# A change to a kernel

A Trainium2 kernel in Tile. Each change is traced through the code before it is run; then its result is given, and at the end why.

## The inputs

From the reference program:

~~~python
D_MODEL = 2048
BATCH = 1
SEQ = 256
DEPTH = 1
GRID_W = 64
CTX_LEN = 256
MIX_WIDTH = D_MODEL
POOL_WIDTH = MIX_WIDTH // 2
POOL_WINDOWS = (2, 4, 8, 16)
N_POOL_GROUPS = len(POOL_WINDOWS)
POOL_GROUP = POOL_WIDTH // N_POOL_GROUPS
MLSTM_WIDTH = MIX_WIDTH - POOL_WIDTH
MLSTM_HEADS = 4
MLSTM_HEAD_DIM = MLSTM_WIDTH // MLSTM_HEADS
CHUNK = 64
QK_CONV = 3
N_GROUPS = 4
EXPERTS_PER_GROUP = 8
N_EXPERTS = N_GROUPS * EXPERTS_PER_GROUP
TOP_K = 2
D_EXPERT = 512
EPS = 1e-6
Q0 = POOL_WIDTH
O0 = Q0 + MLSTM_WIDTH
K0 = O0 + MLSTM_WIDTH
V0 = K0 + MLSTM_WIDTH
G0 = V0 + MLSTM_WIDTH
IN_COLS = G0 + 4 * MLSTM_HEADS
kernel_name = "hymba_pool_mlstm_hmoe_dit_layer"
_drawn_inputs = setup_inputs
def setup_inputs(seed: int = 0) -> dict:
    key = jax.random.key(seed)
    ks = jax.random.split(key, 24)
    nrm = lambda k, s: jax.random.normal(k, s, jnp.float32)
    D = D_MODEL
    fb = jnp.linspace(3.0, 6.0, MLSTM_HEADS)
    zb = jnp.zeros((MLSTM_HEADS,), jnp.float32)
    gate_base = jnp.stack([zb, fb, zb, fb])
    return {
        "x": nrm(ks[0], (BATCH, SEQ, D)),
        "c": nrm(ks[1], (BATCH, D)),
        "ctx": nrm(ks[2], (BATCH, CTX_LEN, D)),
        "c_ctx": nrm(ks[3], (D,)),
        "w_mod": nrm(ks[4], (DEPTH, D, 6 * D)) * (0.5 * D ** -0.5),
        "b_mod": 0.02 * nrm(ks[5], (DEPTH, 6 * D)),
        "norm1_g": 1.0 + 0.02 * nrm(ks[6], (DEPTH, D)),
        "w_in": nrm(ks[7], (DEPTH, D, IN_COLS)) * D ** -0.5,
        "w_conv_q": nrm(ks[8], (DEPTH, QK_CONV, MLSTM_WIDTH)) * QK_CONV ** -0.5,
        "w_conv_k": nrm(ks[9], (DEPTH, QK_CONV, MLSTM_WIDTH)) * QK_CONV ** -0.5,
        "gate_bias": gate_base + 0.1 * nrm(ks[10], (DEPTH, 4, MLSTM_HEADS)),
        "head_norm_g": 1.0 + 0.02 * nrm(ks[11], (DEPTH, MLSTM_WIDTH)),
        "w_pool": nrm(ks[12], (DEPTH, N_POOL_GROUPS, POOL_GROUP, POOL_GROUP)) * POOL_GROUP ** -0.5,
        "pool_scale": 1.0 + 0.02 * nrm(ks[13], (DEPTH, POOL_WIDTH)),
        "w_out": nrm(ks[14], (DEPTH, MIX_WIDTH, D)) * MIX_WIDTH ** -0.5,
        "norm2_g": 1.0 + 0.02 * nrm(ks[15], (DEPTH, D)),
        "w_group": nrm(ks[16], (DEPTH, D, N_GROUPS)) * D ** -0.5,
        "b_group": 0.01 * nrm(ks[17], (DEPTH, N_GROUPS)),
        "w_router": nrm(ks[18], (DEPTH, D, N_EXPERTS)) * D ** -0.5,
        "b_router": 0.01 * nrm(ks[19], (DEPTH, N_EXPERTS)),
        "w1": nrm(ks[20], (DEPTH, N_EXPERTS, D, D_EXPERT)) * D ** -0.5,
        "w3": nrm(ks[21], (DEPTH, N_EXPERTS, D, D_EXPERT)) * D ** -0.5,
        "w2": nrm(ks[22], (DEPTH, N_EXPERTS, D_EXPERT, D)) * D_EXPERT ** -0.5,
        "final_g": 1.0 + 0.02 * nrm(ks[23], (D,)),
    }
def setup_inputs(seed=0):
    import zlib
    import numpy as np
    out = dict(_drawn_inputs(seed))
    spreads = {}
    factors = {'norm1_g': 8.0,
     'head_norm_g': 181.076,
     'pool_scale': 19.667,
     'norm2_g': 13.294,
     'b_group': 33.815,
     'b_router': 31.329,
     'final_g': 25.056,
     'ctx': 3.344,
     'c_ctx': 8.0,
     'w_conv_q': 8.0,
     'w_conv_k': 5.008}
    for name, (base, spread) in spreads.items():
        noise = np.random.default_rng([zlib.crc32(name.encode()), seed]).standard_normal(out[name].shape)
        drawn = base * np.exp(spread * noise) if base else spread * noise
        out[name] = __import__('jax').numpy.asarray(drawn.astype(out[name].dtype))
    for name, factor in factors.items():
        out[name] = (out[name] * factor).astype(out[name].dtype)
    return out
~~~

## The kernel

This version passes the check below. Parts that the changes do not touch are left out, as marked.

~~~python
from contextlib import ExitStack
import numpy as np
import concourse.bass as bass
import concourse.tile as tile
from concourse import mybir
from concourse._compat import with_exitstack
F32 = mybir.dt.float32
F32R = mybir.dt.float32r
I32 = mybir.dt.int32
AF = mybir.ActivationFunctionType
OP = mybir.AluOpType
D = 2048
T = 256
KT = 16
# ... lines 15 to 17 left out
NG = 4
EPG = 8
# ... lines 20 to 24 left out
Q0, O0, K0, V0, G0 = 1024, 2048, 3072, 4096, 5120
NEG = -1e30
# ... lines 27 to 34 stand in the diff
    a[:, C_ID:C_ID + 128] = np.eye(128)
    a[:, C_MF:C_MF + 128] = np.where(i[:, None] <= i[None, :], 0.0, NEG)
    a[:, C_MB:C_MB + 128] = np.where(i[:, None] >= i[None, :], 0.0, NEG)
    a[:, C_UT:C_UT + 128] = i[:, None] < i[None, :]
# ... lines 39 to 45 stand in the diff
    a[:, C_ONE] = 1.0
    a[:, C_IOTA:C_IOTA + 32] = np.arange(32)
    a[:, C_TIE:C_TIE + 4] = np.arange(4, 0, -1)
    a[:, C_TIE + 4:C_TIE + 12] = np.arange(8, 0, -1)
    rows = T // GRID
    p = np.zeros((len(WINDOWS), T, T), np.float64)
    for g, w in enumerate(WINDOWS):
        def box(n):
            m = np.zeros((n, n))
            for t in range(n):
                lo, hi = max(t - w // 2, 0), min(t - w // 2 + w, n)
# ... lines 57 to 62 left out
def hymba_kernel(ctx: ExitStack, tc: tile.TileContext, x, c, ctx_in, c_ctx, w_mod, b_mod, norm1_g, w_in,
                 w_conv_q, w_conv_k, gate_bias, head_norm_g, w_pool, pool_scale, w_out, norm2_g,
                 w_group, b_group, w_router, b_router, w1, w3, w2, final_g, const_a, const_p, out, dbg=None):
    nc = tc.nc
    x, ctx_in, out = x[0], ctx_in[0], out[0]
    w_mod, w_in, w_out = w_mod[0], w_in[0], w_out[0]
    w1, w3, w2 = w1[0], w3[0], w2[0]
    big = ctx.enter_context(tc.tile_pool(name="big", bufs=N_SLOTS))
    cst = ctx.enter_context(tc.tile_pool(name="cst", bufs=1))
# ... lines 72 to 77 left out
    def slot(shape, dt=F32, name="s"):
        n = int(np.prod(shape[1:]))
        assert n <= SLOT
        return big.tile(shape, dt, name=nm(name), tag="slot")
    def ps(shape=(128, 512), name="ps"):
        return psp.tile(list(shape), F32, name=nm(name), tag="ps")
# ... lines 84 to 86 left out
    def small(shape, name, dt=F32, bufs=None):
        tag = GROUP.get(name, name)
        if tag in SIZES:
            bufs = SIZES[tag][1]
        return sml.tile(shape, dt, name=nm(name), tag=tag, **({} if bufs is None else {"bufs": bufs}))
    def dump(name, ap):
        if dbg is not None and name in dbg:
            nc.gpsimd.dma_start(dbg[name], ap)
    act, dve, pe = nc.scalar, nc.vector, nc.tensor
    def mm(out_, lhsT, rhs, start, stop, **kw):
        pe.matmul(out_, lhsT, rhs, start=start, stop=stop, **kw)
    copy_turn = [0]
    def copy(dst, src):
        copy_turn[0] ^= 1
        if copy_turn[0]:
            act.activation(dst, src, AF.Copy)
        else:
            dve.tensor_copy(dst, src)
    def rsqrt(dst, v, w, scale):
        p = v.shape[0]
        a = small([128, 16], "rs_a")[:p, :w]
        b = small([128, 16], "rs_b")[:p, :w]
        dve.tensor_scalar(a, v, scale, EPS, op0=OP.mult, op1=OP.add)
        act.activation(b, a, AF.Sqrt)
        dve.reciprocal(dst, b)
        dve.tensor_tensor(b, dst, dst, op=OP.mult)
        dve.tensor_tensor(b, b, a, op=OP.mult)
        dve.tensor_scalar(b, b, -0.5, 1.5, op0=OP.mult, op1=OP.add)
# ... lines 115 to 126 stand in the diff
            b = seen[kind] = seen.get(kind, -1) + 1
            jobs.append(("in", n, kind, b))
    jobs.append(("pool",))
    for half in range(2):
        if half:
            jobs.append(("join",))
        for cb in range(4):
            for kq in range(2):
                jobs.append(("out", half, cb, kq))
            if half and cb:
                jobs.append(("route", cb - 1))
    N_GROUPS_OF = {"k": 4, "v": 4, "q": 2, "o": 2, "p": 2}
    def groups(job):
        if job[0] == "in":
# ... lines 141 to 146 stand in the diff
        for n in range(4):
            da += [("da", ch, n, kq) for kq in range(4)] + [("df", ch, n)]
# ... lines 149 to 162 stand in the diff
                items.append((t, 0, ("split",) + after[job]))
            for gi in range(groups(job)):
                items.append((t, 1, job + (gi,)))
                t += weight(job)
# ... lines 167 to 177 stand in the diff
        items.sort(key=lambda v: v[:2])
        plan += [v[2] for v in items]
    plan.append(("route", 3, 0))
    stream, tiles, index, issued = [], {}, {}, [0]
    def add_load(key, src):
# ... lines 183 to 196 stand in the diff
            add_load(op, w_out[r0:r0 + 512, cb * 512:cb * 512 + 512].rearrange("(k p) f -> p k f", p=128))
    for g in range(8):
        for jq in range(4):
            for wi, w in ((0, w1), (1, w3)):
# ... lines 201 to 206 stand in the diff
                         .rearrange("p (b d) -> p b d", d=512))
# ... lines 208 to 214 stand in the diff
    def get(key, depth):
        ahead(index[key] + max(depth, 1))
        return tiles.pop(key)
    xt = []
# ... lines 219 to 223 left out
    ca = cst.tile([128, C_N], F32, name="ca")
    nc.scalar.dma_start(ca, const_a)
    ident = ca[:, C_ID:C_ID + 128]
    one = ca[:, C_ONE:C_ONE + 1]
    ones = one.to_broadcast([128, 128])
# ... lines 229 to 238 left out
    nc.scalar.dma_start(prm[96:128], b_mod[0, 3 * D:5 * D].rearrange("(j p) -> j p", p=128))
    pre = slot([128, 3, 512], name="pre")
    scol = pre[:, 0, :].rearrange("p (k m) -> p k m", m=32)
# ... lines 242 to 248 stand in the diff
    dve.memset(gbc, 0.0)
    for g, base in enumerate((0, 64, 32, 96)):
        nc.gpsimd.dma_start(gbc[base:base + 4, :], gate_bias[0, g].rearrange("(h o) -> h o", o=1))
    pj = cst.tile([128, 3, KT], F32, name="pj")
    nc.gpsimd.dma_start(pj[:, 0, :], norm2_g[0].rearrange("(p k) -> p k", k=KT))
    nc.gpsimd.dma_start(pj[:, 1:3, :], b_mod[0, 3 * D:5 * D].rearrange("(c p k) -> p c k", p=128, k=KT))
    rb = cst.tile([128, 36], F32, name="rb")
    nc.gpsimd.dma_start(rb[:, 0:4], b_group.to_broadcast([128, 4]))
    nc.gpsimd.dma_start(rb[:, 4:36], b_router.to_broadcast([128, 32]))
    sc1 = cst.tile([128, KT], F32, name="sc1")
    act.activation(scol[:, :, 0:2], cc, AF.Silu)
# ... lines 260 to 271 stand in the diff
    dve.tensor_copy(pcol, pcol_ps[:, 0:128])
    for j in range(KT):
# ... lines 274 to 280 stand in the diff
    act.activation(gwh, gwr, AF.Copy)
    dve.tensor_tensor(gwl, gwr, gwh.bitcast(F32), op=OP.subtract)
    Acol = cst.tile([128, KT, 2], F32, name="Acol")
    Bcol = cst.tile([128, KT, 2], F32, name="Bcol")
    A2 = cst.tile([128, KT], F32, name="A2")
    B2 = cst.tile([128, KT], F32, name="B2")
    A2p = cst.tile([128, KT], F32, name="A2p")
    B2p = cst.tile([128, KT], F32, name="B2p")
    gbc_t, open_ps, open_da = {}, {}, {}
    xh, xl = {}, {}
    RING = 15
    def do_pa(ch, n, kq):
        if kq == 0:
# ... lines 294 to 327 stand in the diff
        if kq == 0:
            open_da[ch, n] = small([128, 512], "da")
        a = open_da[ch, n]
        if (ch, n) in ON_POOL:
# ... lines 332 to 345 left out
    def do_df(ch, n):
        a = open_da.pop((ch, n))
        js = slice(4 * n, 4 * n + 4)
        if ch in (3, 4):
# ... lines 350 to 365 left out
        else:
# ... lines 367 to 369 left out
            o = ps(name="adab")
            mm(o, ones, a, True, True)
            gs = gbc_t[ch][:, n * 512:n * 512 + 512]
            dve.tensor_tensor(gs, gs, o, op=OP.add)
# ... lines 374 to 384 stand in the diff
            for i, (a, b) in enumerate(((sh, mh), (sh, ml), (sl, mh))):
                mm(out_, a(k), b(k), first and k == 0 and i == 0, last and k == nk - 1 and i == 2)
    acc, done = {}, set()
    def accumulate(n, dst, src, turn):
# ... lines 389 to 395 left out
    def do_in(n, kind, b, gi):
        hi, lo = parts_of["in", n, kind, b]
        p = ps(name="p" + kind)
        if kind == "k":
            if (kind, b) not in acc:
# ... lines 401 to 413 stand in the diff
                    acc[kind, r] = slot([128, 2, NH, HA], name="vacc")
                    nc.gpsimd.memset(acc[kind, r][:, :, :, HD:HA], 1.0)
                accumulate(n, acc[kind, r][:, tt % 2, 2 * b:2 * b + 2, 0:HD],
                           p.rearrange("p (h d) -> p h d", d=HD), tt)
            else:
                if kind not in acc:
                    acc[kind] = slot([128, 2, 1024], name=kind + "acc")
                accumulate(n, acc[kind][:, tt, 512 * b:512 * b + 512], p, tt)
        if gi == N_GROUPS_OF[kind] - 1:
            parts_of.pop(("in", n, kind, b))
# ... lines 424 to 431 stand in the diff
    def do_pool(gi):
        if gi == 0:
            pool_s["m"] = slot([128, NG, 2, 256], name="pm")
# ... lines 435 to 438 left out
        ct = gi % 8
# ... lines 440 to 456 left out
    def to_cat(half, ct, src, scale):
        hi, lo = cat[half]
        act.activation(hi[:, ct, :], src, AF.Copy, scale=scale)
        dve.scalar_tensor_tensor(lo[:, ct, :], src, scale, hi[:, ct, :].bitcast(F32), op0=OP.mult, op1=OP.subtract)
    hb = {}
    sq = cst.tile([128, 2, 4], F32, name="sq")
    def do_out(half, cb, kq, gi):
        hi, lo = parts_of["out", half, cb, kq]
        ch_, cl_ = cat[half]
        tt = gi
# ... lines 467 to 488 left out
    sc = cst.tile([64, 8], F32, name="sc")
# ... lines 490 to 495 left out
    def until(*key):
        while key not in done:
            yield
# ... lines 499 to 501 left out
        act.activation(dst, src, AF.Copy, scale=wcol(1))
# ... lines 503 to 505 left out
    def mlstm():
# ... lines 507 to 548 left out
        act.activation(A, A, AF.Exp, bias=sc[:, 3:4])
# ... lines 550 to 555 left out
        for step in range(2):
            for rs, rev in ((fw, False), (bw, True)):
                tl = 1 - step if rev else step
                cs = slice(128 * tl, 128 * tl + 128)
# ... lines 560 to 571 left out
        for tl in range(2):
            cs = slice(128 * tl, 128 * tl + 128)
            act.activation(WI[:, cs], M[:, cs], AF.Exp, scale=-1.0, bias=mi[:, tl:tl + 1])
        dve.tensor_tensor(FL, B, M, op=OP.add)
        act.activation(FL, FL, AF.Exp, scale=-1.0)
        yield
        cps = ps(name="cols")
        for i, src in enumerate((A[:, 0:128], A[:, 128:256], R[:, 0:128], R[:, 128:256], RX,
                                 WI[:, 0:128], WI[:, 128:256], FL[:, 0:128])):
# ... lines 581 to 587 left out
        dve.tensor_copy(cols[:, 8, :], cps2[:, 0:64])
        yield
# ... lines 590 to 602 stand in the diff
            for u in range(2):
                for tt in range(2):
                    pe.transpose(p[:, 256 * u + 128 * tt:256 * u + 128 * tt + 128],
                                 acc["q"][:, tt, 128 * (2 * c2 + u):128 * (2 * c2 + u) + 128], ident)
# ... lines 607 to 611 left out
        for ct in range(8):
# ... lines 613 to 617 left out
        for lt in range(2):
            for c4 in range(2):
                p = ps(name="kt")
                for u in range(4):
                    pe.transpose(p[:, 128 * u:128 * u + 128],
# ... lines 623 to 629 stand in the diff
            vw = slot([128, 2, NH, HA], name="vw")
            for lt in range(2):
# ... lines 632 to 637 left out
                    p = ps(name="pc")
# ... lines 639 to 727 left out
        for ct in range(8):
            p = ps(name="mt")
            for tt in range(2):
# ... lines 731 to 736 stand in the diff
            p = ps(name="ht")
            for u in range(2):
                j = 4 * cb + jj + u
# ... lines 740 to 752 left out
    def do_join():
        for _ in side:
            pass
        wr = slot([128, KT, 36], name="wr")
        nc.gpsimd.dma_start(wr[:, :, 0:4], w_group[0].rearrange("(j p) f -> p j f", p=128))
# ... lines 758 to 763 stand in the diff
            next(side, None)
        elif kind == "split":
# ... lines 766 to 770 left out
        elif kind == "route":
            do_route(a[0])
# ... lines 773 to 788 stand in the diff
    dump("L", L.rearrange("p a b -> p (a b)"))
    def bc(ap, n):
        return ap[:, :, None].to_broadcast([128, 2, n])
# ... lines 792 to 794 left out
        dve.tensor_reduce(mx, v, axis=mybir.AxisListType.X, op=OP.max)
        dve.tensor_tensor(s, v, bc(mx, n), op=OP.is_equal)
        dve.tensor_tensor(s, s, tie[:, None, :].to_broadcast([128, 2, n]), op=OP.mult)
        dve.tensor_reduce(t, s, axis=mybir.AxisListType.X, op=OP.max)
        dve.tensor_tensor(oh, s, bc(t, n), op=OP.is_equal)
    rt = cst.tile([128, 2, 40], F32, name="rt")
    gmx, m1, m2, sg, se, pg, w1c, w2c = (cst.tile([128, 2], F32, name=f"rt{i}") for i in range(8))
    goh, e1, e2 = rt[:, :, 0:4], rt[:, :, 4:12], rt[:, :, 12:20]
# ... lines 803 to 811 stand in the diff
                          L[:, tt, 4:36].rearrange("p (g e) -> p g e", e=EPG),
                          goh[:, tt, :, None].to_broadcast([128, NG, EPG]), op=OP.mult)
    dve.tensor_reduce(s8.rearrange("p t (e o) -> p t e o", o=1),
                      t32.rearrange("p t (g e) -> p t e g", e=EPG), axis=mybir.AxisListType.X, op=OP.add)
    tie8 = ca[:, C_TIE + 4:C_TIE + 12]
# ... lines 817 to 858 stand in the diff
    dve.tensor_reduce(ovs, ov, axis=mybir.AxisListType.XY, op=OP.add)
    dve.tensor_tensor(ov, ov, cw, op=OP.mult)
    ovp = ps(name="ovp")
# ... lines 862 to 899 stand in the diff
                ws = [get(("w13", g, jq, wi, e), RING) for e in range(4)]
                for u in range(4):
                    j = 4 * jq + u
# ... lines 903 to 908 left out
        p = ps(name="het")
        for k in range(4):
# ... lines 911 to 932 stand in the diff
        with drm as dp:
            ovd = dp.tile([NE, 128, 2], F32, name="ovd")
            nc.sync.dma_start(ovd.rearrange("e p t -> p t e"), ov)
            fT = [slot([128, 8, 256], name="fT") for _ in range(2)]
            for tt in range(2):
                hr = slot([128, D], name="hr")
                dve.tensor_scalar(hr, hb[tt], rstd2[:, tt:tt + 1], None, op0=OP.mult)
                for j in range(KT):
                    p = ps(name="oht")
                    pe.transpose(p[:, 0:128], hr[:, j:D:KT], ident)
                    act.activation(fT[j // 8][:, j % 8, 128 * tt:128 * tt + 128], p[:, 0:128], AF.Identity,
                                   scale=A2p[:, j:j + 1], bias=B2p[:, j:j + 1])
            with tc.For_i(0, NE, 1) as ev:
                wcol = small([128, 2], "wcol")
                nc.sync.dma_start(wcol, ovd[bass.ds(ev, 1)].rearrange("o p t -> p (o t)"))
                hp = [[ps(name="oh") for _ in range(2)] for _ in range(2)]
                for wi, w in ((0, w1), (1, w3)):
                    for jq in range(4):
                        wt = slot([128, 4, 512], name="ow")
                        nc.sync.dma_start(wt, w[bass.ds(ev, 1)].rearrange("o (p k) f -> p (o k) f", k=KT)
                                          [:, 4 * jq:4 * jq + 4, :])
                        for u in range(4):
                            j = 4 * jq + u
                            for tt in range(2):
                                mm(hp[wi][tt], fT[j // 8][:, j % 8, 128 * tt:128 * tt + 128], wt[:, u, :],
                                   j == 0, j == KT - 1)
                hT = slot([128, 4, 256], name="ohT")
                for tt in range(2):
                    he = small([128, 512], "he")
                    act.activation(he, hp[0][tt], AF.Silu)
                    dve.tensor_tensor(he, he, hp[1][tt], op=OP.mult)
                    dve.tensor_scalar(he, he, wcol[:, tt:tt + 1], None, op0=OP.mult)
                    p = ps(name="oht")
                    for k in range(4):
                        pe.transpose(p[:, 128 * k:128 * k + 128], he[:, k:FF:4], ident)
                    dve.tensor_copy(hT[:, :, 128 * tt:128 * tt + 128], p.rearrange("p (a b) -> p a b", b=128))
                for b in range(4):
                    wt = slot([128, 4, 512], name="ow")
                    cs = slice(512 * b, 512 * b + 512)
                    nc.sync.dma_start(wt, w2[bass.ds(ev, 1)].rearrange("o (p k) d -> p (o k) d", k=4)[:, :, cs])
                    for tt in range(2):
                        p = ps(name="oy")
                        for k in range(4):
                            mm(p, hT[:, k, 128 * tt:128 * tt + 128], wt[:, k, :], k == 0, k == 3)
# ... lines 977 to 993 stand in the diff
def build(inputs, dbg_shapes=None):
    import concourse.bacc as bacc
    nc = bacc.Bacc("TRN2", target_bir_lowering=False, num_devices=1)
    arrays, args = {}, []
    ca, cp = shape_constants()
    for name in _INS + ['const_a', 'const_p']:
        a = np.ascontiguousarray({'const_a': ca, 'const_p': cp}[name] if name.startswith('const_') else inputs[name])
        arrays[f"in_{name}_dram"] = a
        args.append(nc.dram_tensor(f"in_{name}_dram", a.shape, mybir.dt.from_np(a.dtype), kind="ExternalInput").ap())
    args.append(nc.dram_tensor("out_0_dram", (1, T, D), F32, kind="ExternalOutput").ap())
    dbg = None
    if dbg_shapes:
        dbg = {n: nc.dram_tensor(f"dbg_{n}", s, F32, kind="ExternalOutput").ap() for n, s in dbg_shapes.items()}
# ... lines 1007 to 1014 left out
~~~

## The check

Each version is built for the chip and then run in the instruction-level simulator with its race detector on. The run must end, and the outputs must be finite and agree with the reference within bounds. A version can fail by a data race, a semaphore race, a deadlock, NaN or inf, wrong values, a read of memory that it has not written, or a refusal by the build. The simulator fills memory that was never written with NaN and refuses most reads of bytes that still belong to an earlier tile. Tile gives a tile its slot at its first write; tiles of one tag take their slots in the order in which the code first writes them, while other ready work may be reordered; a deadlock over slots is found when the kernel is built.

## Change 1, to the kernel above

~~~diff
--- before.py
+++ after.py
@@ -27,8 +27,13 @@
 CAP = 32
 SLOT = NH * HA * 2
 N_SLOTS = 22
-C_ID, C_MF, C_MB, C_UT, C_PERM, C_SEL, C_IOTA, C_TIE, C_ONE = 0, 128, 256, 384, 512, 640, 656, 688, 700
-C_N = 701
+LAST_BLOCKS = ((0, 512), (512, 512), (1024, 512), (1536, 256), (1792, 256))
+KG = (2, 4, 4, 4, 2)
+KG0 = (0, 2, 6, 10, 14)
+LAST = len(KG) - 1
+BIAS_ROW = (3, 0, 1, 2, 4)
+C_ID, C_MF, C_MB, C_UT, C_PERM, C_SEL, C_IOTA, C_TIE, C_ONE = 0, 128, 256, 384, 512, 640, 660, 692, 704
+C_N = 705
 def shape_constants():
     a = np.zeros((128, C_N), np.float32)
     i = np.arange(128)
@@ -39,7 +44,7 @@
     for g, base in enumerate((0, 64, 32, 96)):
         for h in range(NH):
             a[4 * g + h, C_PERM + base + h] = 1.0
-    for b in range(8):
+    for b in range(2 * len(KG)):
         for r in range(2):
             a[r::32, C_SEL + 2 * b + r] = 1.0
             a[2 + b, C_SEL + 2 * b + r] = 1.0
@@ -115,12 +120,12 @@
         dve.tensor_tensor(dst, dst, b, op=OP.mult)
     PRE = 4
     SIDE_STEPS = 48
-    DA_SHARE = (13, 13, 13, 41)
+    DA_SHARE = (0, 8, 9, 9, 54)
     ON_POOL = ((2, 1), (4, 0), (4, 3), (3, 2), (5, 1), (5, 3))
     IN_COLS = {"k": K0, "v": V0, "q": Q0, "o": O0, "p": 0}
-    in_order = {n: "kkvvqqoopp" if n < 3 else "kkqqvvoopp" for n in range(4)}
+    in_order = {n: "kqkqvovopp" if n < LAST else "kkqqvvoopp" for n in range(LAST + 1)}
     jobs = []
-    for n in range(4):
+    for n in range(LAST + 1):
         seen = {}
         jobs.append(("gates", n))
         for kind in in_order[n]:
@@ -141,6 +146,8 @@
             return N_GROUPS_OF[job[2]]
         return {"gates": 1, "pool": 16, "out": 2}.get(job[0], 1)
     def weight(job):
+        if job[0] in ("gates", "in"):
+            return KG[job[1]] / 4
         return 0.33 if job[0] == "pool" else 0.0 if job[0] in ("join", "route") else 1.0
     da = []
     for ch in (2, 4, 3, 5):
@@ -149,14 +156,13 @@
     def pa_steps(n):
         r = []
         for ch in range(2):
-            r += [("pa", ch, n, kq) for kq in range(4)] + [("pc", ch, n)]
-        return r + [("xn", n, jj) for jj in range(4)]
+            r += [("pa", ch, n, kq) for kq in range(KG[n])] + [("pc", ch, n)]
+        return r + [("xn", n, jj) for jj in range(KG[n])]
     loaders = [j for j in jobs if j[0] in ("in", "out")]
     after = dict(zip(loaders, loaders[1:]))
     plan = pa_steps(0) + [("split",) + loaders[0]]
     starts = [i for i, j in enumerate(jobs) if j[0] == "gates"] + [jobs.index(("join",)), len(jobs)]
-    n_da = 0
-    for n in range(5):
+    for n in range(LAST + 2):
         items, t = [], 0.0
         for job in jobs[starts[n]:starts[n + 1]]:
             if job in after:
@@ -167,11 +173,11 @@
         def spread(ops, f0, f1):
             for i, op in enumerate(ops):
                 items.append((t * (f0 + (f1 - f0) * (i + 0.5) / len(ops)), 2, op))
-        if n < 3:
+        if n < LAST:
             spread(pa_steps(n + 1), 0.0, 0.95)
-        if n == 3:
+        if n == LAST:
             spread([("side",)] * SIDE_STEPS, 0.02, 0.97)
-        take = len(da) if n == 4 else min(len(da), DA_SHARE[n])
+        take = len(da) if n > LAST else min(len(da), DA_SHARE[n])
         if take:
             spread(da[:take], 0.05, 1.0)
             del da[:take]
@@ -183,14 +189,20 @@
         index[key] = len(stream)
         stream.append((key, src))
     for op in plan:
-        if op[0] in ("pa", "da"):
+        if op[0] == "da":
             _, ch, n, kq = op
             add_load(op, w_mod[:, ch * D + n * 512:ch * D + (n + 1) * 512]
                      .rearrange("(p k) f -> p k f", k=KT)[:, 4 * kq:4 * kq + 4, :])
+        elif op[0] == "pa":
+            _, ch, n, kq = op
+            c0, nk = ch * D + 128 * KG0[n], KT // KG[n]
+            add_load(op, w_mod[:, c0:c0 + 128 * KG[n]]
+                     .rearrange("(p k) f -> p k f", k=KT)[:, nk * kq:nk * kq + nk, :])
         elif op[0] == "split" and op[1] == "in":
             _, _, n, kind, b = op
             c0 = IN_COLS[kind] + 512 * b
-            add_load(op, w_in[512 * n:512 * n + 512, c0:c0 + 512].rearrange("(k p) f -> p k f", p=128))
+            r0 = 128 * KG0[n]
+            add_load(op, w_in[r0:r0 + 128 * KG[n], c0:c0 + 512].rearrange("(k p) f -> p k f", p=128))
         elif op[0] == "split":
             _, _, half, cb, kq = op
             r0 = 1024 * half + 512 * kq
@@ -201,6 +213,11 @@
                 for e in range(4):
                     add_load(("w13", g, jq, wi, e),
                              w[4 * g + e].rearrange("(p k) f -> p k f", k=KT)[:, 4 * jq:4 * jq + 4, :])
+        if g == 7:
+            for i, (c0, wd) in enumerate(LAST_BLOCKS):
+                for e in range(4):
+                    add_load(("w2", g, i, e), w2[4 * g + e].rearrange("(p k) d -> p k d", k=4)[:, :, c0:c0 + wd])
+            break
         for k in range(4):
             for e in range(4):
                 add_load(("w2", g, k, e), w2[4 * g + e].rearrange("(p k) d -> p k d", k=4)[:, k, :]
@@ -208,7 +225,7 @@
     def ahead(upto):
         while issued[0] < min(len(stream), upto):
             key, src = stream[issued[0]]
-            t = slot([128, 4, 512], F32, "raw")
+            t = slot(list(src.shape), F32, "raw")
             nc.sync.dma_start(t, src)
             tiles[key] = t
             issued[0] += 1
@@ -242,7 +259,11 @@
     ball = pre[:, 1, :]
     gacc = pre[0:16, 2, :]
     nc.gpsimd.memset(pre[:, 0:2, :], 0.0)
-    nc.gpsimd.dma_start(ball[2:10, :], b_mod[0, 0:2 * D].rearrange("(b f) -> b f", f=512))
+    for ch in range(2):
+        r0, c0 = 2 + 5 * ch, ch * D
+        nc.gpsimd.dma_start(ball[r0:r0 + 3, :], b_mod[0, c0 + 256:c0 + 1792].rearrange("(b f) -> b f", f=512))
+        for i, c1 in ((3, c0), (4, c0 + 1792)):
+            nc.gpsimd.dma_start(ball[r0 + i:r0 + i + 1, 0:256], b_mod[0:1, c1:c1 + 256])
     gwr = small([128, KT, 16], "gwr")
     nc.gpsimd.dma_start(gwr, w_in[:, G0:].rearrange("(j p) f -> p j f", p=128))
     gbc = cst.tile([128, 1], F32, name="gbc")
@@ -260,12 +281,22 @@
     dve.tensor_copy(sc1, scol[:, :, 0])
     ssq = cst.tile([128, 4], F32, name="ssq")
     rstd1 = cst.tile([128, 4], F32, name="rstd1")
-    xT = [slot([128, 4, 512], name="xT") for _ in range(4)]
-    for i in range(4):
-        act.activation(xT[3].rearrange("p a b -> p (a b)"), xt[i], AF.Square, accum_out=ssq[:, i:i + 1])
-    rsqrt(rstd1, ssq, 4, 1.0 / D)
-    for i in range(4):
-        dve.tensor_scalar(xt[i], xt[i], rstd1[:, i:i + 1], None, op0=OP.mult)
+    scr = cst.tile([128, 2], F32, name="scr")
+    xT = [slot([128, nk, 512], name="xT") for nk in KG]
+    act.activation(scr[:, 0:1], ca[:, C_ONE:C_ONE + 1], AF.Sqrt)
+    for half in range(2):
+        j_ = xT[1 + half].rearrange("p a b -> p (a b)")
+        for i in (2 * half, 2 * half + 1):
+            if i % 2:
+                dve.scalar_tensor_tensor(j_, xt[i], 1.0, xt[i], op0=OP.mult, op1=OP.mult, accum_out=ssq[:, i:i + 1])
+            else:
+                act.activation(j_, xt[i], AF.Square, accum_out=ssq[:, i:i + 1])
+        rsqrt(rstd1[:, 2 * half:2 * half + 2], ssq[:, 2 * half:2 * half + 2], 2, 1.0 / D)
+        for i in (2 * half, 2 * half + 1):
+            if i % 2:
+                dve.tensor_scalar(xt[i], xt[i], rstd1[:, i:i + 1], None, op0=OP.mult)
+            else:
+                act.activation(xt[i], xt[i], AF.Copy, scale=rstd1[:, i:i + 1])
     pcol_ps = ps(name="pcol")
     pe.transpose(pcol_ps[:, 0:128], prm, ident)
     pcol = cst.tile([128, 128], F32, name="pcol")
@@ -274,7 +305,8 @@
         p = ps(name="xtp")
         for i in range(4):
             pe.transpose(p[:, 128 * i:128 * i + 128], xt[i][:, 128 * j:128 * j + 128], ident)
-        copy(xT[j // 4][:, j % 4, :], p)
+        n = max(i for i in range(len(KG)) if KG0[i] <= j)
+        copy(xT[n][:, j - KG0[n], :], p)
     del xt
     gwh = cst.tile([128, KT, 16], F32R, name="gwh")
     gwl = cst.tile([128, KT, 16], F32R, name="gwl")
@@ -294,34 +326,38 @@
             open_ps[ch] = ps(name="ada")
         acc_ = open_ps[ch]
         w = get(("pa", ch, n, kq), PRE)
-        for q in range(4):
-            mm(acc_[32 * q:32 * q + 32, :], scol[:, 4 * kq + q, :], w[:, q, :], kq == 0, kq == 3)
+        nk, wd = KT // KG[n], 128 * KG[n]
+        for i in range(nk):
+            k = nk * kq + i
+            q = k % 4
+            mm(acc_[32 * q:32 * q + 32, 0:wd], scol[:, k, :], w[:, i, :], k < 4, k >= KT - 4)
     def do_pc(ch, n):
+        nk = KG[n]
+        wd = 128 * nk
         parts = small([128, 512], "parts")
-        dve.tensor_tensor(parts, open_ps.pop(ch), ball, op=OP.add)
+        dve.tensor_tensor(parts[:, 0:wd], open_ps.pop(ch)[:, 0:wd], ball[:, 0:wd], op=OP.add)
         o = ps(name="adac")
-        s0 = C_SEL + 2 * (4 * ch + n)
-        for jj in range(4):
+        s0 = C_SEL + 2 * (5 * ch + BIAS_ROW[n])
+        for jj in range(nk):
             mm(o[:, 2 * jj:2 * jj + 2], parts[:, 128 * jj:128 * jj + 128], ca[:, s0:s0 + 2], True, True)
-        ov = o[:, 0:8].rearrange("p (j r) -> p j r", r=2)
-        js = slice(4 * n, 4 * n + 4)
+        ov = o[:, 0:2 * nk].rearrange("p (j r) -> p j r", r=2)
+        js = slice(KG0[n], KG0[n] + nk)
         if ch == 0:
             dve.tensor_copy(Bcol[:, js, :], ov)
         else:
-            dve.scalar_tensor_tensor(Acol[:, js, :], ov, 1.0,
-                                     pcol[:, 4 * n:4 * n + 4, None].to_broadcast([128, 4, 2]),
+            dve.scalar_tensor_tensor(Acol[:, js, :], ov, 1.0, pcol[:, js, None].to_broadcast([128, nk, 2]),
                                      op0=OP.add, op1=OP.mult)
     def do_xn(n, jj):
         if jj == 0:
-            xh[n] = slot([128, 4, 512], F32R, "xh")
-            xl[n] = slot([128, 4, 512], F32R, "xl")
-        j = 4 * n + jj
+            xh[n] = slot([128, KG[n], 512], F32R, "xh")
+            xl[n] = slot([128, KG[n], 512], F32R, "xl")
+        j = KG0[n] + jj
         for r in range(2):
             v = xT[n][:, jj, 256 * r:256 * r + 256]
             nc.gpsimd.tensor_scalar(v, v, Acol[:, j, r:r + 1], Bcol[:, j, r:r + 1], op0=OP.mult, op1=OP.add)
         act.activation(xh[n][:, jj, :], xT[n][:, jj, :], AF.Copy)
         dve.tensor_tensor(xl[n][:, jj, :], xT[n][:, jj, :], xh[n][:, jj, :].bitcast(F32), op=OP.subtract)
-        if jj == 3:
+        if jj == KG[n] - 1:
             xT[n] = None
     def do_da(ch, n, kq):
         w = get(("da", ch, n, kq), PRE)
@@ -374,11 +410,13 @@
     parts_of = {}
     def do_split(key):
         raw = get(("split",) + key, PRE)
-        hi = slot([128, 4, 512], F32R, "hi")
-        lo = slot([128, 4, 512], F32R, "lo")
+        nk = raw.shape[1]
+        hi = slot([128, nk, 512], F32R, "hi")
+        lo = slot([128, nk, 512], F32R, "lo")
         act.activation(hi, raw, AF.Copy)
-        dve.tensor_tensor(lo[:, 0:3, :], raw[:, 0:3, :], hi[:, 0:3, :].bitcast(F32), op=OP.subtract)
-        nc.gpsimd.tensor_tensor(lo[:, 3, :], raw[:, 3, :], hi[:, 3, :].bitcast(F32), op=OP.subtract)
+        d = 3 * nk // 4
+        dve.tensor_tensor(lo[:, 0:d, :], raw[:, 0:d, :], hi[:, 0:d, :].bitcast(F32), op=OP.subtract)
+        nc.gpsimd.tensor_tensor(lo[:, d:, :], raw[:, d:, :], hi[:, d:, :].bitcast(F32), op=OP.subtract)
         parts_of[key] = (hi, lo)
     def mm3(out_, sh, sl, mh, ml, nk, first=True, last=True):
         for k in range(nk):
@@ -401,13 +439,13 @@
                 acc[kind, b] = slot([128, 4, 512], name="kacc")
             cs = slice(128 * gi, 128 * gi + 128)
             mm3(p, lambda k: hi[:, k, cs], lambda k: lo[:, k, cs],
-                lambda k: xh[n][:, k, :], lambda k: xl[n][:, k, :], 4)
+                lambda k: xh[n][:, k, :], lambda k: xl[n][:, k, :], KG[n])
             accumulate(n, acc[kind, b][:, gi, :], p, gi)
         else:
             tt = gi
             ts = slice(128 * tt, 128 * tt + 128)
             mm3(p, lambda k: xh[n][:, k, ts], lambda k: xl[n][:, k, ts],
-                lambda k: hi[:, k, :], lambda k: lo[:, k, :], 4)
+                lambda k: hi[:, k, :], lambda k: lo[:, k, :], KG[n])
             if kind == "v":
                 r = tt // 2
                 if (kind, r) not in acc:
@@ -424,8 +462,8 @@
             done.add((n, kind, b))
     def do_gates(n):
         p = ps(name="pg")
-        mm3(p[0:16, :], lambda k: gwh[:, 4 * n + k, :], lambda k: gwl[:, 4 * n + k, :],
-            lambda k: xh[n][:, k, :], lambda k: xl[n][:, k, :], 4)
+        mm3(p[0:16, :], lambda k: gwh[:, KG0[n] + k, :], lambda k: gwl[:, KG0[n] + k, :],
+            lambda k: xh[n][:, k, :], lambda k: xl[n][:, k, :], KG[n])
         accumulate(n, gacc, p[0:16, :], 0)
     cat = {}
     pool_s = {}
@@ -590,13 +628,13 @@
         kT = [None, None]
         for ct in range(8):
             if ct % 4 == 0:
-                yield from until(3, "k", ct // 4)
+                yield from until(LAST, "k", ct // 4)
                 kT[ct // 4] = slot([128, 4, 512], name="kT")
             conv(kT[ct // 4][:, ct % 4, :], acc["k", ct // 4][:, ct % 4, :],
                  lambda t: pcol[:, 72 + 8 * t + ct:73 + 8 * t + ct])
             yield
         del acc["k", 0], acc["k", 1]
-        yield from until(3, "q", 1)
+        yield from until(LAST, "q", 1)
         qpre = slot([128, 8, 256], name="qpre")
         for c2 in range(4):
             p = ps(name="qt")
@@ -623,7 +661,7 @@
                                  kT[c4][:, u, 256 + 128 * lt:256 + 128 * lt + 128], ident)
                 copy(kc[:, lt, 512 * c4:512 * c4 + 512], p)
             yield
-        yield from until(3, "v", 1)
+        yield from until(LAST, "v", 1)
         vl, vc = acc["v", 0], acc["v", 1]
         Cst = []
         for dr in range(2):
@@ -731,6 +769,7 @@
                 pe.transpose(p[:, 128 * tt:128 * tt + 128], hs[:, tt, 128 * ct:128 * ct + 128], ident)
             to_cat(1, ct, p[:, 0:256], pcol[:, 32 + ct:33 + ct])
     lg, wr_t = [], []
+    rbc = cst.tile([128, 36], F32, name="rbc")
     def do_route(cb):
         wr = wr_t[0]
         for jj in range(0, 4, 2):
@@ -758,6 +797,11 @@
         nc.gpsimd.dma_start(wr[:, :, 4:36], w_router[0].rearrange("(j p) f -> p j f", p=128))
         wr_t.append(wr)
         lg.extend((ps(name="lg0"), ps(name="lg1")))
+        act.activation(scr[:, 1:2], one, AF.Sqrt)
+        c0 = ps(name="c0")
+        for j in range(KT):
+            mm(c0[:, 0:36], B2[:, j:j + 1].to_broadcast([128, 128]), wr[:, j, :], j == 0, j == KT - 1)
+        dve.tensor_tensor(rbc, c0[:, 0:36], rb, op=OP.add)
     for op in plan:
         kind, a = op[0], op[1:]
         if kind == "side":
@@ -773,16 +817,11 @@
         else:
             {"pa": do_pa, "pc": do_pc, "xn": do_xn, "da": do_da, "df": do_df, "in": do_in, "pool": do_pool,
              "out": do_out}[kind](*a)
-    c0 = ps(name="c0")
-    for j in range(KT):
-        mm(c0[:, 0:36], B2[:, j:j + 1].to_broadcast([128, 128]), wr_t[0][:, j, :], j == 0, j == KT - 1)
     ahead(index["w13", 0, 0, 0, 0] + 12)
     s2 = cst.tile([128, 2], F32, name="s2")
     rstd2 = cst.tile([128, 2], F32, name="rstd2")
     dve.tensor_reduce(s2, sq, axis=mybir.AxisListType.X, op=OP.add)
     rsqrt(rstd2, s2, 2, 1.0 / D)
-    rbc = cst.tile([128, 36], F32, name="rbc")
-    dve.tensor_tensor(rbc, c0[:, 0:36], rb, op=OP.add)
     L = cst.tile([128, 2, 36], F32, name="L")
     for tt in range(2):
         dve.scalar_tensor_tensor(L[:, tt, :], lg[tt][:, 0:36], rstd2[:, tt:tt + 1], rbc, op0=OP.mult, op1=OP.add)
@@ -803,9 +842,6 @@
     s8, x8, y8 = rt[:, :, 20:28], rt[:, :, 28:36], rt[:, :, 36:40]
     lgr = L[:, :, 0:4]
     first_max(lgr, 4, ca[:, C_TIE:C_TIE + 4], gmx, goh)
-    dve.tensor_tensor(y8, lgr, bc(gmx, 4), op=OP.subtract)
-    act.activation(y8, y8, AF.Exp)
-    dve.tensor_reduce(sg, y8, axis=mybir.AxisListType.X, op=OP.add)
     t32 = cst.tile([128, 2, 32], F32, name="t32")
     for tt in range(2):
         dve.tensor_tensor(t32[:, tt].rearrange("p (g e) -> p g e", e=EPG),
@@ -817,42 +853,84 @@
     first_max(s8, 8, tie8, m1, e1)
     dve.scalar_tensor_tensor(x8, e1, NEG, s8, op0=OP.mult, op1=OP.add)
     first_max(x8, 8, tie8, m2, e2)
+    cw = cst.tile([128, 2, 32], F32, name="cw")
+    mk = cst.tile([128, 2, 32], F32, name="mk")
+    def by_group(dst, tt, src):
+        dve.tensor_tensor(dst[:, tt].rearrange("p (g e) -> p g e", e=EPG),
+                          goh[:, tt, :, None].to_broadcast([128, NG, EPG]),
+                          src[:, tt, None, :].to_broadcast([128, NG, EPG]), op=OP.mult)
+    dve.tensor_tensor(x8, e1, e2, op=OP.add)
+    pos_t = cst.tile([128, 2, 32], F32, name="pos")
+    for tt in range(2):
+        by_group(mk, tt, x8)
+        p = ps(name="pos")
+        if tt:
+            mm(p[:, 0:32], ones, mk[:, 0], True, False)
+        mm(p[:, 0:32], ca[:, C_UT:C_UT + 128], mk[:, tt], tt == 0, True)
+        dve.scalar_tensor_tensor(pos_t[:, tt], mk[:, tt], -1024.0, p[:, 0:32], op0=OP.mult, op1=OP.add)
+    dve.tensor_scalar(pos_t, pos_t, 1024.0, None, op0=OP.add)
+    iota = ca[:, C_IOTA:C_IOTA + 32]
+    def places(g, val):
+        oh = small([128, 2, 128], "oh")
+        for tt in range(2):
+            for e in range(4):
+                ee = 4 * g + e
+                dve.tensor_scalar(oh[:, tt, 32 * e:32 * e + 32], iota, pos_t[:, tt, ee:ee + 1], val(tt, ee),
+                                  op0=OP.is_equal, op1=OP.mult)
+        return oh
+    def gather(g):
+        oh = places(g, lambda tt, ee: rstd2[:, tt:tt + 1])
+        xg = slot([128, KT, 128], name="xg")
+        for j4 in range(4):
+            p = ps(name="pg")
+            for u in range(4):
+                for tt in range(2):
+                    mm(p[:, 128 * u:128 * u + 128], hb[tt][:, 4 * j4 + u:D:KT], oh[:, tt, :], tt == 0, tt == 1)
+            for u in range(4):
+                j = 4 * j4 + u
+                src = p[:, 128 * u:128 * u + 128]
+                if u % 2:
+                    dve.tensor_scalar(xg[:, j, :], src, A2p[:, j:j + 1], B2p[:, j:j + 1], op0=OP.mult, op1=OP.add)
+                else:
+                    act.activation(xg[:, j, :], src, AF.Identity, scale=A2p[:, j:j + 1], bias=B2p[:, j:j + 1])
+        return xg
+    def scatter_w(g):
+        co = places(g, lambda tt, ee: cw[:, tt, ee:ee + 1])
+        cT = small([128, 2, 128], "cT")
+        p = ps(name="pct")
+        for tt in range(2):
+            pe.transpose(p[:, 128 * tt:128 * tt + 128], co[:, tt, :], ident)
+        dve.tensor_copy(cT.rearrange("p a b -> p (a b)"), p[:, 0:256])
+        return cT
+    acc_h = []
+    fs = cst.tile([128, 2, 8], F32, name="fs")
+    fg_t = []
+    def finish_block(tt, i, cs):
+        t = small([128, 512], "ev")
+        act.activation(t[:, 0:cs.stop - cs.start], acc_h[tt][:, cs], AF.Square, accum_out=fs[:, tt, i:i + 1])
+        dve.tensor_tensor(acc_f[tt][:, cs], acc_h[tt][:, cs], fg_t[0][:, cs], op=OP.mult)
+    nxt = gather(0)
+    dve.tensor_tensor(y8, lgr, bc(gmx, 4), op=OP.subtract)
+    act.activation(y8, y8, AF.Exp)
+    dve.tensor_reduce(sg, y8, axis=mybir.AxisListType.X, op=OP.add)
     dve.tensor_tensor(s8, s8, bc(m1, 8), op=OP.subtract)
     act.activation(s8, s8, AF.Exp)
     dve.tensor_reduce(se, s8, axis=mybir.AxisListType.X, op=OP.add)
     dve.tensor_tensor(m2, m2, m1, op=OP.subtract)
     act.activation(m2, m2, AF.Exp)
     dve.reciprocal(sg, sg)
-    dve.reciprocal(se, se)
-    dve.tensor_copy(w1c, se)
-    dve.tensor_tensor(w2c, m2, se, op=OP.mult)
+    dve.reciprocal(w1c, se)
+    dve.tensor_tensor(w2c, m2, w1c, op=OP.mult)
     dve.tensor_tensor(pg, w1c, w2c, op=OP.add)
     dve.reciprocal(pg, pg)
     dve.tensor_tensor(pg, pg, sg, op=OP.mult)
     dve.tensor_tensor(w1c, w1c, pg, op=OP.mult)
     dve.tensor_tensor(w2c, w2c, pg, op=OP.mult)
-    cw = cst.tile([128, 2, 32], F32, name="cw")
-    mk = cst.tile([128, 2, 32], F32, name="mk")
     for tt in range(2):
         dve.tensor_scalar(x8[:, tt], e2[:, tt], w2c[:, tt:tt + 1], None, op0=OP.mult)
         dve.scalar_tensor_tensor(x8[:, tt], e1[:, tt], w1c[:, tt:tt + 1], x8[:, tt], op0=OP.mult, op1=OP.add)
-    dve.tensor_tensor(e1, e1, e2, op=OP.add)
-    for tt in range(2):
-        for src, dst in ((x8, cw), (e1, mk)):
-            dve.tensor_tensor(dst[:, tt].rearrange("p (g e) -> p g e", e=EPG),
-                              goh[:, tt, :, None].to_broadcast([128, NG, EPG]),
-                              src[:, tt, None, :].to_broadcast([128, NG, EPG]), op=OP.mult)
+        by_group(cw, tt, x8)
     dump("cw", cw.rearrange("p a b -> p (a b)"))
-    pp = ps(name="pos")
-    mm(pp[:, 0:32], ca[:, C_UT:C_UT + 128], mk[:, 0], True, True)
-    pp1 = ps(name="pos1")
-    mm(pp1[:, 0:32], ones, mk[:, 0], True, False)
-    mm(pp1[:, 0:32], ca[:, C_UT:C_UT + 128], mk[:, 1], False, True)
-    pos_t = cst.tile([128, 2, 32], F32, name="pos")
-    for tt, p in ((0, pp), (1, pp1)):
-        dve.scalar_tensor_tensor(pos_t[:, tt], mk[:, tt], -1024.0, p[:, 0:32], op0=OP.mult, op1=OP.add)
-    dve.tensor_scalar(pos_t, pos_t, 1024.0, None, op0=OP.add)
-    iota = ca[:, C_IOTA:C_IOTA + 32]
     ov = cst.tile([128, 2, 32], F32, name="ov")
     dve.scalar_tensor_tensor(ov, pos_t, float(CAP), mk, op0=OP.is_ge, op1=OP.mult)
     ovs = cst.tile([128, 1], F32, name="ovs")
@@ -862,38 +940,8 @@
     mm(ovp[0:1, 0:1], ovs, one, True, True)
     ovi = cst.tile([1, 1], I32, name="ovi")
     dve.tensor_copy(ovi, ovp[0:1, 0:1])
-    acc_h = [slot([128, D], name="acc") for _ in range(2)]
-    for tt in range(2):
-        nc.gpsimd.tensor_copy(acc_h[tt], hb[tt])
-    def gather(g):
-        oh = small([128, 2, 128], "oh")
-        co = small([128, 2, 128], "co")
-        for tt in range(2):
-            for e in range(4):
-                ee = 4 * g + e
-                dve.tensor_scalar(oh[:, tt, 32 * e:32 * e + 32], iota, pos_t[:, tt, ee:ee + 1], rstd2[:, tt:tt + 1],
-                                  op0=OP.is_equal, op1=OP.mult)
-                dve.tensor_scalar(co[:, tt, 32 * e:32 * e + 32], iota, pos_t[:, tt, ee:ee + 1], cw[:, tt, ee:ee + 1],
-                                  op0=OP.is_equal, op1=OP.mult)
-        xg = slot([128, KT, 128], name="xg")
-        for j4 in range(4):
-            p = ps(name="pg")
-            for u in range(4):
-                for tt in range(2):
-                    mm(p[:, 128 * u:128 * u + 128], hb[tt][:, 4 * j4 + u:D:KT], oh[:, tt, :], tt == 0, tt == 1)
-            for u in range(4):
-                j = 4 * j4 + u
-                act.activation(xg[:, j, :], p[:, 128 * u:128 * u + 128], AF.Identity,
-                               scale=A2p[:, j:j + 1], bias=B2p[:, j:j + 1])
-        cT = small([128, 2, 128], "cT")
-        p = ps(name="pct")
-        for tt in range(2):
-            pe.transpose(p[:, 128 * tt:128 * tt + 128], co[:, tt, :], ident)
-        dve.tensor_copy(cT.rearrange("p a b -> p (a b)"), p[:, 0:256])
-        return xg, cT
-    nxt = gather(0)
     for g in range(8):
-        xg, cT = nxt
+        xg = nxt
         h1, h3 = ps(name="h1"), ps(name="h3")
         for jq in range(4):
             for wi, hp in ((0, h1), (1, h3)):
@@ -911,22 +959,43 @@
             pe.transpose(p[:, 128 * k:128 * k + 128], he[:, k:FF:4], ident)
         heT = small([128, 4, 128], "heT")
         act.activation(heT, p.rearrange("p (a b) -> p a b", b=128), AF.Copy)
+        cT = scatter_w(g)
         if g < 7:
             nxt = gather(g + 1)
-        yp = [ps(name="yp") for _ in range(4)]
-        for k in range(4):
-            ws = [get(("w2", g, k, e), RING) for e in range(4)]
+        def scatter(yp, cs):
+            wd = cs.stop - cs.start
+            ye = small([128, 512], "ye")[:, 0:wd]
+            dve.tensor_tensor(ye, yp, gbc_t[5][:, cs], op=OP.mult)
+            for tt in range(2):
+                p = ps(name="sc")[:, 0:wd]
+                mm(p, cT[:, tt, :], ye, True, True)
+                dve.tensor_tensor(acc_h[tt][:, cs], (acc_h if g else hb)[tt][:, cs], p, op=OP.add)
+        if g == 0:
+            acc_h = [slot([128, D], name="acc") for _ in range(2)]
+        if g < 7:
+            yp = [ps(name="yp") for _ in range(4)]
+            for k in range(4):
+                ws = [get(("w2", g, k, e), RING) for e in range(4)]
+                for b in range(4):
+                    for e in range(4):
+                        mm(yp[b][32 * e:32 * e + 32, :], heT[:, k, 32 * e:32 * e + 32], ws[e][:, b, :],
+                           k == 0, k == 3)
             for b in range(4):
+                scatter(yp[b], slice(512 * b, 512 * b + 512))
+        else:
+            fg_t.append(slot([128, D], name="fg"))
+            nc.gpsimd.dma_start(fg_t[0], final_g.rearrange("(o f) -> o f", o=1).to_broadcast([128, D]))
+            acc_f = [slot([128, D], name="accf") for _ in range(2)]
+            act.activation(scr[:, 0:1], one, AF.Sqrt)
+            for i, (c0, wd) in enumerate(LAST_BLOCKS):
+                yp = ps(name="yp")[:, 0:wd]
                 for e in range(4):
-                    mm(yp[b][32 * e:32 * e + 32, :], heT[:, k, 32 * e:32 * e + 32], ws[e][:, b, :], k == 0, k == 3)
-        for b in range(4):
-            cs = slice(512 * b, 512 * b + 512)
-            ye = small([128, 512], "ye")
-            dve.tensor_tensor(ye, yp[b], gbc_t[5][:, cs], op=OP.mult)
-            for tt in range(2):
-                p = ps(name="sc")
-                mm(p, cT[:, tt, :], ye, True, True)
-                dve.tensor_tensor(acc_h[tt][:, cs], acc_h[tt][:, cs], p, op=OP.add)
+                    w = get(("w2", g, i, e), RING)
+                    for k in range(4):
+                        mm(yp[32 * e:32 * e + 32, :], heT[:, k, 32 * e:32 * e + 32], w[:, k, :], k == 0, k == 3)
+                scatter(yp, slice(c0, c0 + wd))
+                for tt in range(2):
+                    finish_block(tt, i, slice(c0, c0 + wd))
     n_over = nc.values_load(ovi[0:1, 0:1], min_val=0, max_val=2 * T)
     with tc.If(n_over > 0):
         drm = tc.tile_pool(name="drm", bufs=1, space=bass.MemoryType.DRAM)
@@ -977,17 +1046,19 @@
                         t = small([128, 512], "ye")
                         dve.tensor_tensor(t, p, gbc_t[5][:, cs], op=OP.mult)
                         dve.tensor_tensor(acc_h[tt][:, cs], acc_h[tt][:, cs], t, op=OP.add)
-    fg = slot([128, D], name="fg")
-    nc.sync.dma_start(fg, final_g.rearrange("(o f) -> o f", o=1).to_broadcast([128, D]))
-    fs = cst.tile([128, 2], F32, name="fs")
+            for tt in range(2):
+                for i, (c0, wd) in enumerate(LAST_BLOCKS):
+                    finish_block(tt, i, slice(c0, c0 + wd))
+    fs2 = cst.tile([128, 2], F32, name="fs2")
     fr_ = cst.tile([128, 2], F32, name="fr")
-    for tt in range(2):
-        j_ = slot([128, D], name="junk")
-        act.activation(j_, acc_h[tt], AF.Square, accum_out=fs[:, tt:tt + 1])
-    rsqrt(fr_, fs, 2, 1.0 / D)
-    for tt in range(2):
-        dve.scalar_tensor_tensor(acc_h[tt], acc_h[tt], fr_[:, tt:tt + 1], fg, op0=OP.mult, op1=OP.mult)
-        nc.sync.dma_start(out[128 * tt:128 * tt + 128, :], acc_h[tt])
+    dve.tensor_reduce(fs2, fs[:, :, 0:len(LAST_BLOCKS)], axis=mybir.AxisListType.X, op=OP.add)
+    rsqrt(fr_, fs2, 2, 1.0 / D)
+    for hf in range(2):
+        cs = slice(1024 * hf, 1024 * hf + 1024)
+        dve.tensor_scalar(acc_f[0][:, cs], acc_f[0][:, cs], fr_[:, 0:1], None, op0=OP.mult)
+        nc.sync.dma_start(out[0:128, cs], acc_f[0][:, cs])
+        act.activation(acc_f[1][:, cs], acc_f[1][:, cs], AF.Copy, scale=fr_[:, 1:2])
+        nc.scalar.dma_start(out[128:256, cs], acc_f[1][:, cs])
 _INS = ['x', 'c', 'ctx', 'c_ctx', 'w_mod', 'b_mod', 'norm1_g', 'w_in', 'w_conv_q', 'w_conv_k', 'gate_bias',
         'head_norm_g', 'w_pool', 'pool_scale', 'w_out', 'norm2_g', 'w_group', 'b_group', 'w_router', 'b_router',
         'w1', 'w3', 'w2', 'final_g']
~~~

### Trace

1. Hunks in order.
- Constants: `KG=(2,4,4,4,2)`, `KG0`, `BIAS_ROW`, `LAST_BLOCKS`; `C_SEL` region widened to 20 columns, `C_N=705`.
- Selector loop runs b to 9.
- `DA_SHARE`, `in_order`, `jobs`, `weight`, `pa_steps`, plan: five K groups.
- Loads: "pa" and "in" shapes follow `KG[n]`; w2 of g=7 goes by column blocks; `raw` takes `src.shape`.
- `ball` rows 2..11 by six DMAs.
- norm1 in two halves on ACT and DVE, junk output into `xT[1+half]`; five `xT` slots; `scr`.
- `do_pa`, `do_pc`, `do_xn`, `do_split`, `do_in`, `do_gates`, `until(LAST,...)`: indices.
- `rbc` and `c0` move into `do_join`.
- Routing reordered; `places`, `gather`, `scatter_w`, `finish_block`.
- Expert loop: `acc_h` first written by `scatter`; `fg`, `acc_f` at g=7.
- Tail: `fs` of 5 blocks, output from `acc_f`.

2. Constants. `C_SEL+2*9+1 = 659 < 660 = C_IOTA`; iota ends at 692, tie at 704, `C_ONE=704 < 705`. Selector b puts ones on rows r, r+32, r+64, r+96 and on row 2+b.

3. Bias rows. For ch: rows r0..r0+2 hold columns 256..1792, which are groups 1, 2, 3 (128·2, 128·6, 128·10). Row r0+3 holds columns 0..256 (group 0), row r0+4 columns 1792..2048 (group 4). Selector row is `2+5*ch+BIAS_ROW[n]` with (3,0,1,2,4): n=0→r0+3, n=1→r0, n=4→r0+4. These match. The half-written rows are covered by `memset(pre[:, 0:2, :], 0.0)`. Rows 2..11 of the matmul output come from `scol` columns 2..11, zero by the same memset.

4. `do_pa`. n=0: nk=8, wd=256, kq 0..1, load [128,8,256], 2048 elements, the size of [128,4,512]. k=0..15, q=k%4; start on k<4, stop on k≥12. Could one start clear another group's bits? The Trainium skill page "PSUM — Partial Sum Buffer" states that the clear covers bank × written quadrants; each q is its own quadrant and gets one start. n=2: nk=4, k=4kq+i, q=i. n=4: c0 = ch·D+1792, width 256, ending at the chunk edge. `do_pc` reads only `[:, 0:wd]` of the accumulator and `parts` columns below 128·nk; `ov` spans 2·nk written columns.

5. `xT` mapping. j=0,1→n=0; j=2..5→n=1; j=10..13→n=3; j=14,15→n=4, jj 0..1. `xT[1]` and `xT[2]` are [128,4,512], 2048 wide as `xt[i]`. The junk writes by ACT and DVE to one tile, then the copies, are write-after-write pairs that Tile tracks. `ssq[:, 2h:2h+2]` is written by both accumulator outputs before `rsqrt` with w=2. The DVE `scalar_tensor_tensor` reads the same SBUF tile twice, same start partition. Whether the builder takes `accum_out` on it is not printed, and the Trainium skill does not say.

6. `do_split`. nk=2: d=1, DVE takes row 0 and GpSimd row 1; nk=4: d=3. All of `lo` is written, GpSimd operands are SBUF, and the output type is that of the former line, over a 3-D slice. Rows of `w_in`: n=4 gives 1792..2048. Each `in_order` string holds two of each of k, q, v, o, p. `accumulate` takes n; its body, and any test on a fixed last index there, in `do_pool` or in `mlstm`, is left out.

7. Plan. `starts` has five gates, join and end: 7 entries, n runs 0..5, `starts[6]` exists. `da` holds 4·4·5 = 80 = 0+8+9+9+54, so segment 4 empties it and segment 5 takes 0. Is `B2` written before `do_join` reads it? Every "df" is spread in segment 4 or earlier, ch 3 included, and "join" opens segment 5, so the write in `do_df` precedes the read in code order. The writing line itself is left out. `rb` comes from the early DMAs, `wr` from the two DMAs just above. `c0` in `do_join` is a local name.

8. PSUM slots. In `do_join`, `lg0`, `lg1` and `c0` are created; `c0` is now first written before `lg`, and released by the `rbc` add. In the expert loop g<7: four `yp` plus `sc` tiles, as before; `pct` moves ahead of the gather and is drained by its copy. At g=7 one `yp` per block: four e groups in four quadrants, each with k==0 as start, e outer. At wd=256, `w` is [128,4,256] and `yp` 256 wide.

9. SBUF slots, `N_SLOTS=22`, early phase. `xt` 4, `xT` 5, `pre` 1 make 10, with raw loads besides; one tile more than before. All `xt` free after the 64 transposes. In segment n, next `xh`/`xl` appear late while `xT` entries drain. With five groups, accumulators (k 2, v 2, q, o, p: 7) fill in segment 0 while `xT[1..4]` (4) live: 7+4+1+`xh`/`xl` 2+hi/lo up to 4+raw about 4 = 22; early in the segment few accumulators exist, and `xT[1]` frees as `xh[1]`/`xl[1]` complete. With `DA_SHARE[0]=0`, the gate tiles of `do_df` do not arrive in segment 0. The exact total depends on left-out allocations and stays open.

10. Slots in the expert loop. Resident: `hb` 2, `acc_h` 2, `gbc_t[5]` possibly 1, `xg` 2: 7, plus `RING=15` gives 22, already at the limit in the former code. New at g=7: `fg` and `acc_f` (3), with no next `xg` and the current one dead after h1/h3. Order of first writes: the get of the last w13 tile of g=7 issues up to 15 ahead, so 14 w2 tiles precede `fg`. Then 14 + `hb` 2 + `acc_h` 2 + gbc 1 + `fg` 1 = 20. Block 0's gets issue further loads, each after which earlier tiles are consumed by matmuls needing no new slot; after block 0, at most 16 of 20 tiles are outstanding, fewer by the ring bound (14). Then `acc_f[0]`, `acc_f[1]`: 14+2+2+1+1+2 = 22. It fits exactly, and later loads wait only on matmuls of earlier tiles. `hb` stays live for the `If` block, and is counted. In the `If`: `hb` 2, `acc_h` 2, gbc, `fg`, `acc_f` 2, `fT` 2, `hr`, `wt`, `hT`: about 14.

11. Routing values. `x8` holds the masked logits until `first_max(..., m2, e2)`, then `e1+e2` for `mk`, then the weights for `cw`; each reader precedes the next writer. `s8` stays raw until its subtract. `pos`: tt=0 one matmul with start and stop; tt=1 `ones·mk0` starts, `UT·mk1` adds. `w1c=1/se`, `w2c=m2·w1c` equals the old formula. `gather(0)` reads `pos_t`, `rstd2`, `hb`, all written; `cw` is first read after `by_group(cw, ...)`. `co` now shares the name "oh"; each tile is consumed before its slot is needed again.

12. Accumulation and tail. g=0 writes `acc_h = hb + p` over four 512 blocks, all 2048 columns; `acc_h` is rebound at function level, which the closures see. `LAST_BLOCKS` covers 0..2048. `finish_block` fills `fs[:, tt, 0..4]`, and the reduce reads only 0:5. The `If` branch repeats it after its adds; `c0` shadowing `c0` harms nothing. Output is acc·g·rstd. A same-engine repeat of `accum_out` into `fs` is taken as an overwrite. The new small tag use "ev" and `cst` growth are small: 16+8+56 bytes.

13. Weighing. No printed line yields a certain fault. The riskiest new access is the first write of `acc_f` under a full ring, closed by the count of 22 against `N_SLOTS = 22`. Open: the segment 0 slot total (deadlock), `accum_out` on the DVE instruction (refusal), left-out lines. The forecast is a pass.

Verdict before the run: it passes the check (chance of passing: 66 in 100).

### Result

The version deadlocked.

~~~text
DeadlockException: Deadlock detected!
Tile ow_1478_8409 (needed by I-8391, BassTileLoopBlock from kernel.py::1014) is waiting for a slot of tag 'slot' of pool 'big' (bufs=22); only 10 of that tag's slots are held (by acc_856_5274, acc_857_5275, accf_1399_8100, accf_1400_8101, fT_1437_8289, fT_1438_8290, fg_1398_8098, gb_634_3958, h_573_3674, h_582_3714), but this control-flow block can't start until as many are free as its body uses.
If the tiles on a line above must be live at the same time, raise bufs= for their tag or give some of them another tag.
  line 1083, in kernel: nc, arrays = build(inputs)
  line 1078, in build: with tile.TileContext(nc) as tc:
~~~

## Trying a fix

The message says the `tc.For_i` block needs all its body's slots free at its start. Ten are held: `acc` 2, `accf` 2, `fT` 2, `fg`, `gb`, `h` 2; 22 - 10 = 12 are free. The body creates 13 tiles of tag "slot": 2 * 4 "ow" for `w1` and `w3`, one "ohT", four "ow" for `w2`. Before the change `acc_f` and `fg` were not alive there, so 7 + 13 = 20 fitted; the change's three extra tiles make 23. Step 10 counted only one `wt`. One slot must be supplied. `acc_f` and `fg` serve `finish_block` after the loop, so they stay. The four `w2` loads can share one tile, each written whole after the previous block's matmuls. No other `For_i` is printed.

~~~diff
--- before.py
+++ after.py
@@ -1036,6 +1036,6 @@
                         pe.transpose(p[:, 128 * k:128 * k + 128], he[:, k:FF:4], ident)
                     dve.tensor_copy(hT[:, :, 128 * tt:128 * tt + 128], p.rearrange("p (a b) -> p a b", b=128))
+                wt = slot([128, 4, 512], name="ow")
                 for b in range(4):
-                    wt = slot([128, 4, 512], name="ow")
                     cs = slice(512 * b, 512 * b + 512)
                     nc.sync.dma_start(wt, w2[bass.ds(ev, 1)].rearrange("o (p k) d -> p (o k) d", k=4)[:, :, cs])
~~~

The body now creates 8 + 1 + 1 = 10 slot tiles, and 10 held tiles leave 12 free, so the block can start with two to spare. Rewriting `wt` adds waits between each load and the earlier matmuls, which Tile derives from the accesses. No memory is added. The remaining risk is a second fault behind the deadlock, in the repeated `finish_block` calls, the new tail, or values the build error never let the check compare. Chance of passing: 82 in 100.

The patched version passed the check.

The build now passes the slot check, which confirms that fewer body tiles cure the fault; the patched version was not run on a chip. The pass does not prove the exact counting rule, or that these inputs enter the `If`. The patch gives up overlap: each `w2` load in the fallback loop waits for the previous block's matmuls. All parts of the change stay.

## Why change 1 failed

The rule comes from the message: a `tc.For_i` block cannot start until as many slots are free as its body uses. That the body's tiles of a tag count in full at entry, with no reuse between them, is inferred; it fits the counts. Earlier, `fg` was first written after the `If`, and `acc_f` did not exist. By that count neither `fg` alone (8 + 13 = 21) nor the two `acc_f` tiles alone (9 + 13 = 22) would have gone over 22; the three together do.

On a chip. The build stops while the instructions are being ordered, so no program exists and nothing reaches a chip.

The trace in hindsight. Step 10 went wrong in its last line, "about 14". Its held set was right, but the listed terms sum to 13. It counted `wt` once, as if the count at the start of the `tc.For_i` block let the body's tiles reuse each other's freed slots. The printed body writes `slot(..., name="ow")` under `for wi`, `for jq` and again under `for b`; counting these loops out, with the one "ohT", against the free slots would have shown the shortage. Step 13 then held that "No printed line yields a certain fault", which was false, named the `acc_f` write under the ring as the main risk and left the loop off its open list. Step 12's sum for the `cst` growth, "16+8+56 bytes", is short by 8 even before padding: `ca` grows by 16 and `fs` by 56, and `scr` and `fs2` are new at 8 each, 88 in all before padding; this had no effect.

To carry over. When a change makes tiles of a tag that the body does not use live across a `tc.For_i` block, or adds tiles of that tag to the body of such a block, add the tiles held at loop entry to every tile of that tag that the body creates, with its Python loops unrolled, and compare the sum with `bufs`.
